# A change to a kernel

A Trainium2 kernel in raw Bass. Each change is traced through the code before it is run; then its result is given, and at the end why.

## The inputs

From the reference program:

~~~python
D_MODEL = 1024
BATCH = 1
SEQ = 512
DEPTH = 2
N_MIXERS = 2
N_HEADS = 16
A_LATENT = 128
A_VHEAD = 64
IDX_HEADS = 8
IDX_DIM = 64
TOPK_MAX = 256
Q_BLOCK = 128
B_KV_HEADS = 2
B_HEAD_DIM = 64
WINDOW = 128
D_FF = ((8 * D_MODEL + 3 * 256 - 1) // (3 * 256)) * 256
REL_BUCKETS = 32
REL_MAX_DIST = 128
EPS = 1e-6
A_SIZES = [N_HEADS * A_LATENT, A_LATENT, IDX_HEADS * IDX_DIM, IDX_DIM, IDX_HEADS]
A_IN = sum(A_SIZES)
B_SIZES = [N_HEADS * B_HEAD_DIM, B_KV_HEADS * B_HEAD_DIM, B_KV_HEADS * B_HEAD_DIM]
B_IN = sum(B_SIZES)
N_A_LAYERS = (DEPTH + 1) // 2
N_B_LAYERS = DEPTH // 2
kernel_name = "hybrid_dsa_swa_sink_t5bias_swiglu"
_drawn_inputs = setup_inputs
def setup_inputs(seed: int = 0) -> dict:
    key = jax.random.key(seed)
    ks = jax.random.split(key, 20)
    f = jnp.float32
    def w(k, shape, fan_in):
        return jax.random.normal(k, shape, f) * (fan_in ** -0.5)
    def gain(k, shape):
        return 1.0 + 0.02 * jax.random.normal(k, shape, f)
    return {
        "x": jax.random.normal(ks[0], (BATCH, SEQ, D_MODEL), f),
        "rel_bias": 0.5 * jax.random.normal(ks[1], (REL_BUCKETS, N_HEADS), f),
        "attn_norm": gain(ks[2], (DEPTH, D_MODEL)),
        "ffn_norm": gain(ks[3], (DEPTH, D_MODEL)),
        "final_norm": gain(ks[4], (D_MODEL,)),
        "a_w_in": w(ks[5], (N_A_LAYERS, D_MODEL, A_IN), D_MODEL),
        "a_latent_norm": gain(ks[6], (N_A_LAYERS, A_LATENT)),
        "a_w_uv": w(ks[7], (N_A_LAYERS, N_HEADS, A_LATENT, A_VHEAD), A_LATENT),
        "a_w_out": w(ks[8], (N_A_LAYERS, N_HEADS * A_VHEAD, D_MODEL), N_HEADS * A_VHEAD),
        "b_w_in": w(ks[9], (N_B_LAYERS, D_MODEL, B_IN), D_MODEL),
        "b_b_in": 0.02 * jax.random.normal(ks[10], (N_B_LAYERS, B_IN), f),
        "b_sinks": 0.5 * jax.random.normal(ks[11], (N_B_LAYERS, N_HEADS), f),
        "b_w_out": w(ks[12], (N_B_LAYERS, N_HEADS * B_HEAD_DIM, D_MODEL), N_HEADS * B_HEAD_DIM),
        "b_b_out": 0.02 * jax.random.normal(ks[13], (N_B_LAYERS, D_MODEL), f),
        "ffn_w_gate_up": w(ks[14], (DEPTH, D_MODEL, 2 * D_FF), D_MODEL),
        "ffn_w_down": w(ks[15], (DEPTH, D_FF, D_MODEL), D_FF),
    }
def setup_inputs(seed=0):
    import zlib
    import numpy as np
    out = dict(_drawn_inputs(seed))
    spreads = {}
    factors = {'ffn_norm': 2.842,
     'final_norm': 8.289,
     'a_latent_norm': 6.796,
     'b_b_in': 21.914,
     'b_sinks': 31.51,
     'b_b_out': 18.451}
    for name, (base, spread) in spreads.items():
        noise = np.random.default_rng([zlib.crc32(name.encode()), seed]).standard_normal(out[name].shape)
        drawn = base * np.exp(spread * noise) if base else spread * noise
        out[name] = __import__('jax').numpy.asarray(drawn.astype(out[name].dtype))
    for name, factor in factors.items():
        out[name] = (out[name] * factor).astype(out[name].dtype)
    return out
~~~

## The kernel

This version passes the check below. Parts that the changes do not touch are left out, as marked.

~~~python
from contextlib import ExitStack
import numpy as np
import concourse.bass as bass
from concourse import mybir
F32 = mybir.dt.float32
F32R = mybir.dt.float32r
ALU = mybir.AluOpType
ACT = mybir.ActivationFunctionType
P = 128
D = 1024
T = 512
DM = D // P
NB = T // P
FF = 2816
FT = FF // P
H = 16
R = 128
DH = 64
JI = 8
# ... lines 20 to 25 left out
OFF = [0, P, 3 * P, 6 * P]
CAUSAL = 10 * P
OFFB = [0, P, 3 * P, 5 * P]
# ... lines 29 to 32 left out
S_A1, S_A2, S_AO, S_F0, S_D0 = 0, 3, 11, 15, 37
# ... lines 34 to 67 left out
def trunk(nc, x_in, rel_bias, par_in, a_w_in, a_w_uv, a_w_out, b_w_in, b_sinks, b_w_out,
          w_gate_up, w_down, consts, bias_row, bias_toep, out):
    ctx = ExitStack()
    with ctx:
# ... lines 72 to 118 left out
        rsum = sb("rsum", [P, 2, NB], F32, am)
        rinv = sb("rinv", [P, 2, NB], F32, am)
# ... lines 121 to 126 left out
        qi_hi, qi_lo = oT_hi[:, 0:4, :], oT_lo[:, 0:4, :]
# ... lines 128 to 130 left out
        prob = (prob0[:, :], raw[:, 1, 0:CAUSAL])
        c_nrm = sq[:, 1, :]
        relu = q_all[:, 12:16, :]
# ... lines 134 to 171 left out
        ps = ctx.enter_context(nc.psum_tensor("ps", [P, 8, T], F32))
# ... lines 173 to 185 left out
        x_new = sem("x_new")
# ... lines 187 to 196 left out
        qi_h, qi_l = sem("qi_h"), sem("qi_l")
# ... lines 198 to 210 left out
        exp_done = sem("exp_done")
        rinv_done, nrm_done = sem("rinv_done"), sem("nrm_done")
# ... lines 213 to 244 left out
        def _(sp):
# ... lines 246 to 271 left out
            def feed_forward(layer, s_gu, s_d):
                w = w_gate_up[layer]
                with sp.Fori(0, FT // 2) as i:
                    for v in range(2):
                        slab(s_gu + v, i, two_halves(w, (2 * i + v) * P, (2 * i + v) * P + FF))
                with sp.Fori(0, DM) as m:
# ... lines 278 to 293 left out
            with sp.Fori(0, 4) as i:
                for v in range(2):
                    slab(S_A2 + v, i, wide(a_w_in[0], (2 * i + v) * 256))
# ... lines 297 to 308 left out
            for n in range(S_AO, S_AO + 2):
                slab(n, 0, wide(a_w_out[0], (n - S_AO) * 256))
            toep_in(2, 0)
            toep_in(3, 1)
            with sp.Fori(2, H // 2) as i:
# ... lines 314 to 319 left out
            for n in range(S_AO + 2, S_F0):
                slab(n, 0, wide(a_w_out[0], (n - S_AO) * 256))
# ... lines 322 to 361 left out
        def _(pool):
            def split_lo(n, it=0):
                for half in range(2):
                    pool.wait_ge(hi_done, 2 * n + half + 1 + 4 * it)
                    nc.gpsimd.tensor_tensor(pieces(w_lo, n)[half], pieces(raw, n)[half],
                                            pieces(w_hi, n)[half].bitcast(F32), ALU.subtract)\
                        .then_inc(lo_done, 1)
# ... lines 369 to 376 left out
            pool.wait_ge(tab_in, TAB)
            pool.wait_ge(set_up, 5)
            for i in range(1, NB):
                d = OFF[i] - P + i * P
                nc.gpsimd.tensor_tensor(work[:, d:d + P], work[:, d:d + P], causal, ALU.subtract)\
                    .then_inc(acc_zero, 1)
            for n in range(S_A2 + 2):
                split_lo(n)
            def q_part(h, par):
                n0 = held(pool, h + 1)
                pool.wait_ge(tab_in, TAB)
                pool.wait_ge(qh_done, n0)
                nc.gpsimd.tensor_tensor(q_lo[:, par, :], q_all[:, h, :],
                                        q_hi[:, par, :].bitcast(F32), ALU.subtract).then_inc(ql_done, 1)
            split_lo(S_A2 + 2)
            split_lo(S_A2 + 3)
            q_part(0, 0)
            q_part(1, 1)
            with pool.Fori(0, 2) as i:
                for v in range(2):
                    split_lo(S_A2 + 4 + v, i)
            split_lo(S_AO)
            def head(hh, it=0):
                h, par = hh + 2 * it, hh % 2
                if 2 <= hh < H:
                    q_part(h, par)
                if hh < H:
                    for i in range(NB):
                        n = (i + 1) * P
                        mask = causal if i == 0 else work[:, OFF[i] - P:OFF[i] - P + n]
                        if i == 0:
                            if hh == 0:
                                pool.wait_ge(c_tr, 1)
                            n0 = held(pool, 16 * (hh // 2 + 1 + it))
                            pool.wait_ge(tab_in, TAB)
                            pool.wait_ge(toep_full[par], n0)
                        if hh == 0 and i > 0:
                            pool.wait_ge(mask_done, i)
                        if hh > 0:
                            pool.wait_ge(neg_done, 4 * h - 3 + i)
                        nc.gpsimd.tensor_tensor(bm[:, OFF[i]:OFF[i] + n], toep[:, par, T - n:T], mask, ALU.add)\
                            .then_inc(bias_done, 1)
                if hh >= 3:
                    c0, p1 = (1 - par) * DH, 1 - par
                    pool.wait_ge(uvh_done, h - 2)
                    nc.gpsimd.tensor_tensor(uv_lo[:, p1, c0:c0 + DH], uv_raw[:, p1, :],
                                            uv_hi[:, p1, c0:c0 + DH].bitcast(F32), ALU.subtract)\
# ... lines 424 to 436 stand in the diff
                with pool.Fori(0, (FT - 2) // 2) as i:
                    for v in range(2):
                        split_lo(s_gu + 2 + v, i)
                split_lo(s_d)
                split_lo(s_d + 1)
                with pool.Fori(0, (2 * DM - 2) // 2) as i:
                    for v in range(2):
                        split_lo(s_d + 2 + v, i)
            feed_forward(S_F0, S_D0)
            split_lo(S_BK)
            split_lo(S_BK + 1)
            pool.wait_ge(unit_done, U_BK)
            nc.gpsimd.memset(v_hi[:, :, :, :].bitcast(F32), 0.0).then_inc(pad_done, 1)
            nc.gpsimd.memset(v_lo[:, :, :, :].bitcast(F32), 0.0).then_inc(pad_done, 1)
            split_lo(S_BQ + 1)
            for j in range(DM):
                par = j % 2
                pool.wait_ge(bqh_done, j + 1)
                nc.gpsimd.tensor_tensor(bq_lo[:, par, :], bq_raw[:, par, :],
                                        bq_hi[:, par, :].bitcast(F32), ALU.subtract).then_inc(bql_done, 1)
                for a in range(2):
                    if j >= 2:
                        pool.wait_ge(bneg_done, 8 * (j - 1))
                    pool.wait_ge(btoep_full[par], 32 * (j // 2 + 1))
                    nc.gpsimd.tensor_tensor(b_bm[:, par, a, :], b_toep[:, par, a, :], window, ALU.add)\
                        .then_inc(bbias_done, 1)
                if j % 2 == 0:
                    split_lo(S_BQ + 2 + j // 2)
            for n in range(S_BO + 2, S_F1 + 2):
                split_lo(n)
            feed_forward(S_F1, S_D1)
        @block.tensor
        def _(pe):
            def mm3(dst, wh, wl, xh, xl, start, stop, **kw):
                nc.tensor.matmul(dst, wh, xh, start=start, stop=False, **kw)
                nc.tensor.matmul(dst, wh, xl, start=False, stop=False, **kw)
                return nc.tensor.matmul(dst, wl, xh, start=False, stop=stop, **kw)
            def tile(dst, n, it, col, ncol, rhs_hi, rhs_lo, k0=0, nk=DM, start=True, stop=True):
                second = (CUT_DOWN if nk == KD else CUT_WIDE)[0] // ncol
                if S_BQ <= n < S_BO:
                    second = 1
                for k in range(nk):
                    if col == 0 and k in (0, second):
                        pe.wait_ge(lo_done, 2 * n + 1 + (k > 0 or second == 1) + 4 * it)
                    c = k * ncol + col
                    last = mm3(dst, w_hi[:, n % 2, c:c + P], w_lo[:, n % 2, c:c + P],
                               rhs_hi(k0 + k), rhs_lo(k0 + k), start and k == 0, stop and k == nk - 1)
                last.then_inc(unit_done, 1)
            def first_tiles(dst, n, e):
                for k in range(DM):
                    if k in (0, CUT_WIDE[0] // 256):
                        pe.wait_ge(lo_done, 2 * n + 1 + (k > 0))
                    pe.wait_ge(xlo_done, DM * e + k + 1)
                    for u in range(2):
                        c = k * 256 + u * P
                        last = mm3(dst[u], w_hi[:, n % 2, c:c + P], w_lo[:, n % 2, c:c + P],
                                   xh(k), xl(k), k == 0, k == DM - 1)
                        if k == DM - 1:
                            last.then_inc(unit_done, 1)
            def xh(k):
                return xs(xs_hi, k)
            def xl(k):
                return xs(xs_lo, k)
            def norm_sum(e):
                pe.wait_ge(ss_done, DM * (e + 1))
                nc.tensor.matmul(ps[:, 6, :], ones[:, :], ss[:, :], start=True, stop=True).then_inc(ss_sum, 1)
            pe.wait_ge(tab_in, TAB)
            pe.wait_ge(small_in, 16)
            nc.tensor.transpose(ps[:, 7, 0:59], par_rows, ident[0:59, 0:59]).then_inc(par_t, 1)
            for m in range(DM):
                if m == 0:
                    pe.wait_ge(x_in_s, 16 * NB)
                if m >= 4:
                    pe.wait_ge(x_new, m - 3)
                for t in range(NB):
                    last = nc.tensor.transpose(ps[:, m % 4, t * P:(t + 1) * P],
                                               x_tok[:, t, m * P:(m + 1) * P], ident)
                last.then_inc(x_tr, 1)
# ... lines 515 to 525 stand in the diff
            for i in range(1, NB):
                last = nc.tensor.transpose(ps[:, 7, i * JI:(i + 1) * JI], kw[DH:DH + JI, i * P:(i + 1) * P],
                                           ident[DH:DH + JI, DH:DH + JI])
            last.then_inc(w_tr, 1)
            pe.wait_ge(craw_done, 1)
# ... lines 531 to 537 stand in the diff
                pe.wait_ge(qa_done, h + 1)
                pe.wait_ge(lo_done, 2 * n + 2)
                for j in range(JI):
# ... lines 541 to 548 stand in the diff
                    last = mm3(ps[:, 4 + h % 2, :], w_hi[:, n % 2, c:c + P], w_lo[:, n % 2, c:c + P],
                               xh(j), xl(j), j == 0, j == DM - 1)
                last.then_inc(unit_done, 1)
            pe.wait_ge(csq_done, 1)
            nc.tensor.matmul(ps[:, 6, :], ones[:, :], sq[:, 0, :], start=True, stop=True).then_inc(css_sum, 1)
            pe.wait_ge(relu_done, 3 * JI)
            pe.wait_ge(qa_done, 4)
            tile(ps[:, 3, :], S_A2 + 1, 0, P, 256, xh, xl)
            pe.wait_ge(cn_done, 1)
            for s in range(NB):
                last = nc.tensor.transpose(ps[:, 7, s * P:(s + 1) * P], c_nrm[:, s * P:(s + 1) * P], ident)
            last.then_inc(c_tr, 1)
            with pe.Fori(0, 3) as i:
                for v in range(4):
                    pe.wait_ge(qa_done, 4 * i + v + 3)
                    tile(ps[:, v, :], S_A2 + 2 + v // 2, i, (v % 2) * P, 256, xh, xl)
            pe.wait_ge(cT_l, 1)
            pe.wait_ge(qa_done, H + 1)
            def out_first(s0, hi, lo, done, ks):
                for k in ks:
                    pe.wait_ge(done, k + 1)
                    pe.wait_ge(lo_done, 2 * s0 + 2)
                    for u in range(2):
                        c = k * 256 + u * P
                        last = mm3(ps[:, u, :], w_hi[:, s0 % 2, c:c + P], w_lo[:, s0 % 2, c:c + P],
                                   hi[:, k, :], lo[:, k, :], k == 0, k == DM - 1)
                        if k == DM - 1:
                            last.then_inc(unit_done, 1)
            def out_rest(s0, e, hi, lo):
                for m in range(2, DM):
                    if m >= 4:
                        pe.wait_ge(x_new, DM * e + m - 3)
                    tile(ps[:, m % 4, :], s0 + m // 2, 0, (m % 2) * P, 256,
                         lambda k: hi[:, k, :], lambda k: lo[:, k, :])
            def step(kk, it=0):
                k, par = kk + 2 * it, kk % 2
                if 2 <= kk < H + 2:
                    h = k - 2
                    if kk == 2:
                        pe.wait_ge(qa_done, H + 2)
                    pe.wait_ge(nrm_done, h + 1)
                    for s in range(NB):
                        b, c0 = ((3, 0), (4, 0), (5, 0), (5, 2 * P))[s]
                        if s < 3 and kk >= 3:
                            pe.wait_ge(ptl_done, 3 * h - 2 + s)
                        for i in range(s, NB):
                            last = nc.tensor.transpose(ps[:, b, c0 + (i - s) * P:c0 + (i - s + 1) * P],
                                                       prob[par][:, OFF[i] + s * P:OFF[i] + (s + 1) * P], ident)
                        if s != 2:
                            last.then_inc(pt_done, 1)
                if kk < H:
                    pe.wait_ge(ql_done, k + 1)
                    for b, rows in enumerate(((0, 1), (2,), (3,))):
                        if kk >= 1:
                            pe.wait_ge(neg_done, 4 * k - 2 + b)
                        for i in rows:
                            c0 = P if i == 1 else 0
                            n = (i + 1) * P
                            last = mm3(ps[:, b, c0:c0 + n], q_hi[:, par, i * P:(i + 1) * P],
                                       q_lo[:, par, i * P:(i + 1) * P], cT_hi[:, 0:n], cT_lo[:, 0:n],
                                       True, True)
                        last.then_inc(lg_done, 1)
                if 2 <= kk < H + 2:
                    h = k - 2
                    for s in range(NB):
# ... lines 614 to 621 left out
                        last = mm3(ps[:, 6, s * P:T], c_hi[:, s, :], c_lo[:, s, :],
                                   pt_hi[:, par, c0:c0 + n], pt_lo[:, par, c0:c0 + n], s == 0, s == NB - 1)
                    last.then_inc(o_done, 1)
                if 3 <= kk < H + 3:
                    h, p1 = k - 3, 1 - par
                    pe.wait_ge(ol_done, h + 1)
                    pe.wait_ge(uvl_done, h + 1)
                    if p1 == 0 and kk >= 5:
                        pe.wait_ge(oTl_done, (kk - 3) // 2 + it)
                    mm3(ps[:, 7, :], uv_hi[:, p1, :], uv_lo[:, p1, :], o_hi[:, p1, :], o_lo[:, p1, :],
                        p1 == 0, p1 == 1).then_inc(uv_done, 1)
            for kk in range(4):
                step(kk)
            with pe.Fori(0, 5) as i:
                step(4, i)
                step(5, i)
            for kk in range(14, H + 3):
                step(kk)
                if kk == H:
                    pe.wait_ge(neg_done, 4 * H)
                    out_first(S_AO, oT_hi, oT_lo, oTl_done, range(0, 3))
                if kk == H + 1:
                    out_first(S_AO, oT_hi, oT_lo, oTl_done, range(3, 6))
            out_first(S_AO, oT_hi, oT_lo, oTl_done, range(6, DM))
            def feed_forward(layer, e, s_gu, s_d):
# ... lines 647 to 651 left out
                pe.wait_ge(x_new, DM * e + 6)
                first_tiles((ps[:, 0, :], ps[:, 1, :]), s_gu, e)
                norm_sum(e)
                ff_tile(1)
                with pe.Fori(0, (FT - 2) // 2) as i:
                    ff_tile(2, i)
                    ff_tile(3, i)
                def down_tile(m, it):
                    pe.wait_ge(x_new, DM * (e + 1) + m - 1 + 2 * it)
# ... lines 661 to 665 left out
                def y_turn(m, it):
                    pe.wait_ge(y_done, m + 2 * it + 1)
                    pe.wait_ge(y_copied, m + 2 * it + 1)
                    for t in range(NB):
                        last = nc.tensor.transpose(ps[:, m % 2, t * P:(t + 1) * P],
                                                   y_t[:, m % 2, t * P:(t + 1) * P], ident)
                    last.then_inc(y_tr, 1)
                if layer == 0:
                    with pe.Fori(0, DM // 2) as i:
                        for v in range(2):
                            down_tile(v, i)
                else:
                    down_tile(0, 0)
                    with pe.Fori(0, DM // 2 - 1) as i:
# ... lines 680 to 685 left out
            out_rest(S_AO, 1, oT_hi, oT_lo)
            feed_forward(0, 1, S_F0, S_D0)
            first_tiles((ps[:, 0, :], ps[:, 1, :]), S_BK, 2)
            norm_sum(2)
# ... lines 690 to 692 left out
            for s in range(NB):
                last = nc.tensor.transpose(ps[:, 7, s * P:(s + 1) * P], kv[:, 1, s * P:(s + 1) * P], ident)
            last.then_inc(v_tr, 1)
            def b_project(u):
# ... lines 697 to 699 left out
                for k in range(DM):
                    c = k * 256 + (u % 2) * P
                    last = mm3(ps[:, 4, :], w_hi[:, n % 2, c:c + P], w_lo[:, n % 2, c:c + P],
                               xh(k), xl(k), k == 0, k == DM - 1)
                last.then_inc(unit_done, 1)
            def b_turn(h2, a, k):
                par = k % 2
                pe.wait_ge(bnrm_done, 2 * h2 + a + 1)
                for b in range(2):
                    if k >= 3 or a == 1:
                        pe.wait_ge(bptl_done, 4 * h2 + 2 * a - 1 + b)
                    for s in (2 * b, 2 * b + 1):
                        c0 = (s % 2) * 2 * P
                        own = OFFB[s] + (P if s else 0)
                        last = nc.tensor.transpose(ps[:, 5 + b, c0:c0 + P], b_prob[:, par, a, own:own + P], ident)
                        if s < NB - 1:
                            nxt = OFFB[s + 1]
                            last = nc.tensor.transpose(ps[:, 5 + b, c0 + P:c0 + 2 * P],
                                                       b_prob[:, par, a, nxt:nxt + P], ident)
                    last.then_inc(bpt_done, 1)
# ... lines 720 to 722 left out
            def b_step(k):
# ... lines 724 to 727 left out
                for a in range(2):
                    if k < DM:
# ... lines 730 to 732 left out
                        for b in range(2):
                            if k >= 1:
                                pe.wait_ge(bneg_done, 8 * (k - 1) + 4 * a + 2 * b + 2)
                            for i in (2 * b, 2 * b + 1):
# ... lines 737 to 739 left out
                                last = mm3(ps[:, 2 * a + b, c0:c0 + n], bq_hi[r, par, i * P:(i + 1) * P],
                                           bq_lo[r, par, i * P:(i + 1) * P], bk_hi[r, k0:k0 + n],
                                           bk_lo[r, k0:k0 + n], True, True)
                            last.then_inc(blg_done, 1)
# ... lines 744 to 747 left out
                if 2 <= k < DM + 2:
                    for a in range(2):
                        for s in range(NB):
# ... lines 751 to 757 left out
                            last = mm3(ps[:, 7, s * P:s * P + n], v_hi[:, a, s, :], v_lo[:, a, s, :],
                                       bpt_hi[:, a, s * 2 * P:s * 2 * P + n], bpt_lo[:, a, s * 2 * P:s * 2 * P + n],
                                       a == 0 and s == 0, a == 1 and s == NB - 1, skip_group_check=True)
                    last.then_inc(bo_done, 1)
# ... lines 762 to 773 left out
            for t in range(NB):
                last = nc.tensor.matmul(ps[:, 6, t:t + 1], ss[:, t * P:(t + 1) * P], ones[:, 0:1],
                                        start=True, stop=True)
            last.then_inc(ss_sum, 1)
        @block.scalar
        def _(act):
# ... lines 780 to 788 left out
            def split_after(m, it=0):
                split_hi(m + 2, it, units_through(m) + (1 if is_down(m) else 2) * 2 * it)
            def new_x(e, m, par, gain=None):
# ... lines 792 to 795 left out
                act.wait_ge(x_new, n0)
# ... lines 797 to 801 left out
                    act.wait_ge(ss_done, n1)
                nc.scalar.activation(sq[:, par, :], x[:, m, :], ACT.Square).then_inc(sq_done, 1)
            def xs_hi_m(m):
                return xs_hi[:, bass.ds(m * T, T)]
            def norm(e):
                act.wait_ge(ss_sum, e + 1)
                nc.scalar.activation(std[:, :], ps[:, 6, :], ACT.Sqrt, bias=eps[:, 0:1], scale=1.0 / D)\
                    .then_inc(std_done, 1)
            def load_table(func):
                nc.scalar.activation(spare[:, 0:1], eps[:, :], func)
            for t in (1, 3):
                act.dma_start(x_tok[:, t, :], x_in[0, t * P:(t + 1) * P, :]).then_inc(x_in_s, 16)
                if t == 1:
                    act.dma_start(par_rows, par_in).then_inc(small_in, 16)
            act.dma_start(hot, consts[0:BUCKETS, C_HOT:C_END]).then_inc(hot_in, 16)
            act.dma_start(rel_sb, rel_bias).then_inc(hot_in, 16)
            act.wait_ge(set_up, 4)
            load_table(ACT.Sqrt)
            act.wait_ge(par_done, 1)
            for m in range(DM):
                act.wait_ge(x_new, m + 1)
                nc.scalar.activation(xs_hi_m(m), x[:, m, :], ACT.Copy,
                                     scale=params[:, GAIN[0] + m:GAIN[0] + m + 1]).then_inc(xhi_done, 1)
                if m in (1, 3):
                    split_half(0, m // 2)
            split_hi(1)
            for m in range(DM):
                nc.scalar.activation(sq_first[:, m, :], x[:, m, :], ACT.Square).then_inc(sq_done, 1)
            norm(0)
            split_after(0)
            act.wait_ge(ki_dup, 1)
            nc.scalar.copy(ki_hi, ps[:, 4, :]).then_inc(ki_h, 1)
            for u in range(2):
                act.wait_ge(unit_done, u + 3)
                nc.scalar.copy(qi_hi[:, u, :], ps[:, 2 + u, :]).then_inc(qi_h, 1)
            split_after(1)
            for u in range(2):
                act.wait_ge(unit_done, u + 5)
                nc.scalar.copy(qi_hi[:, 2 + u, :], ps[:, u, :]).then_inc(qi_h, 1)
            split_after(2)
            act.wait_ge(craw_done, 1)
            act.wait_ge(ss_done, DM)
            nc.scalar.activation(sq[:, 0, :], c_raw, ACT.Square).then_inc(csq_done, 1)
            act.wait_ge(row_out, 16)
            for i in range(1, NB):
                for j in range(JI):
                    d = (i - 1) * JI + j
# ... lines 849 to 855 stand in the diff
            act.wait_ge(css_sum, 1)
            nc.scalar.activation(std[:, :], ps[:, 6, :], ACT.Sqrt, bias=eps[:, 0:1], scale=1.0 / R)\
                .then_inc(cstd_done, 1)
            load_table(ACT.Exp)
            act.wait_ge(cn_done, 1)
            nc.scalar.copy(cT_hi[:, :], c_nrm).then_inc(cT_h, 1)
            act.wait_ge(c_tr, 1)
            nc.scalar.copy(c_hi[:, :, :].rearrange("p a b -> p (a b)"), ps[:, 7, :]).then_inc(c_h, 1)
            def q_head(h, par):
                n0 = held(act, 3 * (h - 1))
                act.wait_ge(tab_in, TAB)
                if not (isinstance(h, int) and h < 2):
                    act.wait_ge(lg_done, n0)
                act.wait_ge(qa_done, h + 3 if isinstance(h, int) else H + 2)
                nc.scalar.copy(q_hi[:, par, :], q_all[:, h, :]).then_inc(qh_done, 1)
            def uv_head(h, par, it):
                n0 = held(act, 16 * (it + 1))
                n1 = held(act, h - 1)
                act.wait_ge(tab_in, TAB)
                act.wait_ge(uv_full[par], n0)
                if not (isinstance(h, int) and h < 2):
                    act.wait_ge(uv_done, n1)
                nc.scalar.copy(uv_hi[:, par, par * DH:(par + 1) * DH], uv_raw[:, par, :]).then_inc(uvh_done, 1)
            def step(kk, it=0):
                k, par = kk + 2 * it, kk % 2
                if 2 <= kk < H + 2:
                    h = k - 2
                    for b, (c0, n) in enumerate(((0, 4 * P), (4 * P, 3 * P), (7 * P, 3 * P))):
                        act.wait_ge(pt_done, 3 * h + b + 1)
                        nc.scalar.copy(pt_hi[:, par, c0:c0 + n], ps[:, 3 + b, 0:n]).then_inc(pth_done, 1)
                if 1 <= kk < H - 1:
                    q_head(k + 1, 1 - par)
                if 2 <= kk < H + 2:
                    uv_head(k - 2, par, (kk - 2) // 2 + it)
                if kk < H:
                    for i in range(NB):
                        n = (i + 1) * P
                        act.wait_ge(neg_done, 4 * k + i + 1)
                        nc.scalar.activation(prob[par][:, OFF[i]:OFF[i] + n], prob[par][:, OFF[i]:OFF[i] + n],
                                             ACT.Exp, bias=low[:, par, i:i + 1], scale=-1.0,
                                             accum_out=rsum[:, par, i:i + 1]).then_inc(exp_done, 1)
                if 2 <= kk < H + 2:
                    act.wait_ge(o_done, k - 1)
                    if kk >= 4:
                        act.wait_ge(uv_done, k - 3)
                    nc.scalar.copy(o_hi[:, par, :], ps[:, 6, :]).then_inc(oh_done, 1)
                if 3 <= kk < H + 3 and par == 0:
                    n0 = held(act, k - 2)
                    act.wait_ge(tab_in, TAB)
                    act.wait_ge(uv_done, n0)
                    nc.scalar.copy(oT_hi[:, (kk - 4) // 2 + it, :], ps[:, 7, :]).then_inc(oTh_done, 1)
# ... lines 907 to 915 stand in the diff
                step(4, i)
# ... lines 917 to 922 stand in the diff
                        split_after(s0 + v, i)
                        for u in range(2):
                            new_x(e, 2 * v + u + 4 * i, u, GAIN[e])
            def feed_forward(layer, e, s_gu, s_d):
                norm(e)
                load_table(ACT.Silu)
                def ff_tile(j, it=0):
                    split_after(s_gu + j, it)
                    t = FT * layer + j + 2 * it
                    act.wait_ge(gate_done, t + 1)
                    nc.scalar.activation(silu[:, :], gate[:, :], ACT.Silu).then_inc(silu_done, 1)
                    n0 = held(act, t + 1)
                    act.wait_ge(tab_in, TAB)
                    act.wait_ge(glu_done, n0)
                    nc.scalar.copy(act_hi[:, j + 2 * it, :], glu[:, j % 2, :]).then_inc(ah_done, 1)
                with act.Fori(0, (FT - 2) // 2) as i:
                    ff_tile(0, i)
                    ff_tile(1, i)
                ff_tile(FT - 2)
                ff_tile(FT - 1)
                load_table(ACT.Sqrt)
                def down_tile(m, it=0):
                    for c in range(2):
                        if s_d + 2 * m + c + 2 < S_END:
                            split_after(s_d + 2 * m + c, 2 * it)
                    if e + 1 < 4:
                        new_x(e + 1, m + 2 * it, m % 2, GAIN[e + 1])
                    else:
                        last_x(m, it)
                def last_x(m, it):
                    mm, par = m + 2 * it, m % 2
                    new_x(4, mm, par)
                    if m >= 2:
                        act.wait_ge(tab_in, TAB)
                        act.wait_ge(y_tr, mm - 1)
                    nc.scalar.activation(y_t[:, par, :], x[:, mm, :], ACT.Copy,
                                         scale=params[:, bass.ds(G_FINAL + mm, 1)]).then_inc(y_done, 1)
                    if m >= 1:
                        y_copy(mm - 1, 1 - par)
                if e + 1 < 4:
                    with act.Fori(0, (DM - 2) // 2) as i:
                        down_tile(0, i)
                        down_tile(1, i)
                else:
                    nc.scalar.copy(spare[:, 1:2], eps[:, :]).then_inc(y_copied, 2)
                    down_tile(0)
                    down_tile(1)
                    with act.Fori(0, (DM - 4) // 2) as i:
# ... lines 971 to 981 left out
            out_proj(S_AO, 1)
# ... lines 983 to 985 left out
            split_after(S_BK)
# ... lines 987 to 1012 left out
            split_after(S_BQ)
            b_bias(2)
            def b_step(k):
# ... lines 1016 to 1029 left out
                if k in (1, 3, 5):
                    split_after(S_BQ + (k + 1) // 2)
                for a in range(2):
                    if k < DM:
                        for i in range(NB):
                            n = P if i == 0 else 2 * P
                            at = b_prob[:, par, a, OFFB[i]:OFFB[i] + n]
                            act.wait_ge(bneg_done, 8 * k + 4 * a + i + 1)
                            nc.scalar.activation(at, at, ACT.Exp, bias=b_low[:, par, a, i:i + 1], scale=-1.0,
# ... lines 1039 to 1059 left out
        def _(dve):
            def lo_part(dst, src, hi, done):
                nc.vector.tensor_tensor(dst, src, hi, ALU.subtract).then_inc(done, 1)
            def new_x(e, m, par, gain=None):
                c = DM * e + m
                if gain is not None:
                    dve.wait_ge(xhi_done, c + 1)
                    nc.vector.scalar_tensor_tensor(xs_lo[:, bass.ds(m * T, T)], x[:, m, :],
                                                   params[:, bass.ds(gain + m, 1)],
                                                   xs_hi[:, bass.ds(m * T, T)].bitcast(F32),
                                                   ALU.mult, ALU.subtract).then_inc(xlo_done, 1)
# ... lines 1071 to 1074 left out
            def norm(e):
                dve.wait_ge(std_done, e + 1)
                nc.vector.reciprocal(rstd[:, :], std[:, :]).then_inc(rstd_done, 1)
# ... lines 1078 to 1080 left out
            nc.vector.memset(rsum[:, :, :], 0.0).then_inc(qa_done, 2)
# ... lines 1082 to 1085 left out
            for m in range(DM + 1):
                if m < DM:
                    dve.wait_ge(x_tr, m + 1)
                    nc.vector.tensor_copy(x[:, m, :], ps[:, m % 4, :]).then_inc(x_new, 1)
                if m >= 1:
                    dve.wait_ge(xhi_done, m)
                    nc.vector.scalar_tensor_tensor(xs_lo[:, (m - 1) * T:m * T], x[:, m - 1, :],
                                                   params[:, GAIN[0] + m - 1:GAIN[0] + m],
                                                   xs_hi[:, (m - 1) * T:m * T].bitcast(F32),
                                                   ALU.mult, ALU.subtract).then_inc(xlo_done, 1)
# ... lines 1096 to 1106 left out
            nc.vector.tensor_tensor(kw[0:DH, :], ps[0:DH, 0, :], rstd[0:DH, :], ALU.mult).then_inc(kw_done, 1)
            nc.vector.tensor_copy(kw[DH:DH + JI, :], ps[DH:DH + JI, 0, :]).then_inc(kw_done, 1)
            dve.wait_ge(unit_done, 2)
            nc.vector.tensor_tensor(c_raw, ps[:, 1, :], rstd[:, :], ALU.mult).then_inc(craw_done, 1)
# ... lines 1111 to 1115 left out
            for u in range(4):
                dve.wait_ge(qi_h, u + 1)
                lo_part(qi_lo[:, u, :], ps[:, (2, 3, 0, 1)[u], :], qi_hi[:, u, :].bitcast(F32), qi_l)
            def q_scale(h, bank):
                dve.wait_ge(unit_done, U_A2 + 1 + h)
                nc.vector.scalar_tensor_tensor(q_all[:, h, :], ps[:, bank, :], -float(R) ** -0.5, rstd[:, :],
                                               ALU.mult, ALU.mult).then_inc(qa_done, 1)
            def topk_round(r):
                for i in range(1, NB):
                    n0 = held(dve, 6 * r + 1)
                    dve.wait_ge(acc_done, 3 * JI)
                    dve.wait_ge(topk, n0)
                    nc.vector.max(top8[:, i - 1, :], work[:, OFF[i] - P:OFF[i] - P + (i + 1) * P])\
                        .then_inc(topk, 1)
                for i in range(1, NB):
                    row = work[:, OFF[i] - P:OFF[i] - P + (i + 1) * P]
                    n0 = held(dve, 6 * r + 1 + i)
                    dve.wait_ge(acc_done, 3 * JI)
                    dve.wait_ge(topk, n0)
                    nc.vector.match_replace(out=row, in_to_replace=top8[:, i - 1, :], in_values=row,
                                            imm_value=TAKEN).then_inc(topk, 1)
            dve.wait_ge(w_done, 1)
            dve.wait_ge(acc_zero, 3)
            dve.wait_ge(row_out, 16)
            for i in range(1, NB):
                n = (i + 1) * P
                row = work[:, OFF[i] - P:OFF[i] - P + n]
                for j in range(JI):
                    d = (i - 1) * JI + j
                    dve.wait_ge(relu_done, d + 1)
                    if j:
                        dve.wait_ge(acc_done, d)
                    nc.vector.scalar_tensor_tensor(row, relu[:, d % 4, 0:n], w_col[:, i - 1, j:j + 1], row,
                                                   ALU.mult, ALU.add).then_inc(acc_done, 1)
                q_scale(i - 1, 4 + (i - 1) % 2)
            dve.wait_ge(cstd_done, 1)
            nc.vector.reciprocal(std[:, :], std[:, :]).then_inc(crstd_done, 1)
            dve.wait_ge(crstd_done, 1)
            nc.vector.scalar_tensor_tensor(c_nrm, c_raw, params[:, G_LAT:G_LAT + 1], std[:, :],
                                           ALU.mult, ALU.mult).then_inc(cn_done, 1)
            dve.wait_ge(cT_h, 1)
            lo_part(cT_lo[:, :], c_nrm, cT_hi[:, :].bitcast(F32), cT_l)
            dve.wait_ge(c_h, 1)
            lo_part(c_lo[:, :, :].rearrange("p a b -> p (a b)"), ps[:, 7, :],
                    c_hi[:, :, :].rearrange("p a b -> p (a b)").bitcast(F32), c_l)
            for r in range(4):
                topk_round(r)
            with dve.Fori(0, 3) as it:
                for v in range(4):
                    q_scale(4 * it + v + 3, (v + 3) % 4)
                    topk_round(4 * it + v + 4)
            dve.wait_ge(topk, 6 * TOPK // 8 + 1)
            for i in range(1, NB):
                row = work[:, OFF[i] - P:OFF[i] - P + (i + 1) * P]
                nc.vector.tensor_scalar(row, row, TAKEN / 2, BIG, ALU.is_ge, ALU.mult).then_inc(mask_done, 1)
# ... lines 1171 to 1176 stand in the diff
                        dve.wait_ge(pth_done, 3 * h + b + 1)
                        lo_part(pt_lo[:, par, c0:c0 + n], ps[:, 3 + b, 0:n],
                                pt_hi[:, par, c0:c0 + n].bitcast(F32), ptl_done)
                if kk < H:
                    for i in range(NB):
                        n = (i + 1) * P
                        b, c0 = ((0, 0), (0, P), (1, 0), (2, 0))[i]
                        n0 = held(dve, 3 * k + b + 1)
                        n1 = held(dve, 4 * k + i + 1)
                        dve.wait_ge(mask_done, 3)
                        dve.wait_ge(lg_done, n0)
                        dve.wait_ge(bias_done, n1)
                        nc.vector.tensor_tensor_reduce(
# ... lines 1190 to 1206 stand in the diff
                if 3 <= kk < H + 3 and par == 0:
                    m = (kk - 4) // 2 + it
                    dve.wait_ge(oTh_done, m + 1)
                    lo_part(oT_lo[:, m, :], ps[:, 7, :], oT_hi[:, m, :].bitcast(F32), oTl_done)
            for kk in range(4):
                step(kk)
            with dve.Fori(0, 5) as i:
                step(4, i)
                step(5, i)
            for kk in range(14, H + 3):
                step(kk)
            def out_proj(u0, e, bias):
                with dve.Fori(0, 2) as i:
                    for v in range(4):
                        m = v + 4 * i
                        dve.wait_ge(unit_done, u0 + 1 + m)
                        if bias is None:
                            nc.vector.tensor_tensor(x[:, m, :], ps[:, v, :], x[:, m, :], ALU.add)\
                                .then_inc(x_new, 1)
                        else:
                            nc.vector.scalar_tensor_tensor(x[:, m, :], ps[:, v, :],
                                                           params[:, bass.ds(bias + m, 1)], x[:, m, :],
                                                           ALU.add, ALU.add).then_inc(x_new, 1)
                        new_x(e, m, v % 2, GAIN[e])
            def feed_forward(layer, e, u_gu, u_d):
                norm(e)
                def ff_tile(v, it):
                    t = FT * layer + v + 2 * it
                    b = 2 * v
                    dve.wait_ge(unit_done, u_gu + 2 * v + 1 + 4 * it)
                    if not (layer == 0 and isinstance(t, int) and t == 0):
                        dve.wait_ge(silu_done, t)
                    nc.vector.tensor_tensor(gate[:, :], ps[:, b, :], rstd[:, :], ALU.mult).then_inc(gate_done, 1)
                    dve.wait_ge(unit_done, u_gu + 2 * v + 2 + 4 * it)
                    nc.vector.tensor_tensor(up[:, :], ps[:, b + 1, :], rstd[:, :], ALU.mult).then_inc(up_done, 1)
                    dve.wait_ge(silu_done, t + 1)
                    dve.wait_ge(up_done, t + 1)
                    nc.vector.tensor_tensor(glu[:, v, :], silu[:, :], up[:, :], ALU.mult).then_inc(glu_done, 1)
                    dve.wait_ge(ah_done, t + 1)
                    nc.vector.tensor_tensor(act_lo[:, v + 2 * it, :], glu[:, v, :],
                                            act_hi[:, v + 2 * it, :].bitcast(F32), ALU.subtract)\
                        .then_inc(al_done, 1)
                ff_tile(0, 0)
                ff_tile(1, 0)
                with dve.Fori(1, FT // 2) as i:
                    ff_tile(0, i)
                    ff_tile(1, i)
                with dve.Fori(0, DM // 2) as i:
                    for v in range(2):
                        m = v + 2 * i
                        dve.wait_ge(unit_done, u_d + 2 + 2 * m)
                        nc.vector.tensor_tensor(x[:, m, :], ps[:, 4 + v, :], x[:, m, :], ALU.add)\
                            .then_inc(x_new, 1)
# ... lines 1260 to 1263 left out
            for a in range(2):
                dve.wait_ge(unit_done, U_BK + 1 + a)
                nc.vector.tensor_tensor(bq_raw[:, a, :], ps[:, a, :], rstd[:, :], ALU.mult).then_inc(kvr_done, 1)
            nc.vector.tensor_scalar(nq_bias[:, :], params[:, B_IN:B_IN + DM], -float(DH) ** -0.5, None, ALU.mult)\
                .then_inc(nqb_done, 1)
            dve.wait_ge(sink_in, 16)
            nc.vector.tensor_scalar(nsink[:, :], sink[:, :], -1.0, None, ALU.mult).then_inc(sink_done, 1)
# ... lines 1271 to 1273 left out
            def b_scale(u):
# ... lines 1275 to 1279 left out
                nc.vector.scalar_tensor_tensor(bq_raw[:, u % 2, :], ps[:, 2 + u if u < 2 else 4, :],
                                               -float(DH) ** -0.5, rstd[:, :], ALU.mult, ALU.mult)\
# ... lines 1282 to 1290 left out
            def b_step(k):
# ... lines 1292 to 1327 left out
                for a in range(2):
                    if 1 <= k < DM + 1:
                        p1 = 1 - par
                        dve.wait_ge(bsinkp_done, 2 * k - 1 + a)
                        nc.vector.tensor_tensor(b_rsum[:, p1, a, :], b_rsum[:, p1, a, :], b_sinkp[:, p1, a, :],
                                                ALU.add).then_inc(brs_done, 1)
                        dve.wait_ge(brs_done, 2 * k - 1 + a)
                        nc.vector.reciprocal(b_rinv[:, p1, a, :], b_rsum[:, p1, a, :]).then_inc(brinv_done, 1)
                        for i in range(NB):
# ... lines 1337 to 1339 left out
                            at = b_prob[:, p1, a, OFFB[i]:OFFB[i] + n]
                            last = nc.vector.tensor_scalar(at, at, b_rinv[:, p1, a, i:i + 1], None, ALU.mult)
                        last.then_inc(bnrm_done, 1)
# ... lines 1343 to 1352 left out
            nc.vector.reciprocal(rstd[:, 0:NB], std[:, 0:NB]).then_inc(rstd_done, 1)
            dve.wait_ge(rstd_done, 5)
            dve.wait_ge(y_copied, DM + 2)
            for t in (0, 2):
                nc.vector.tensor_scalar(y_tok[:, t, :], y_tok[:, t, :], rstd[:, t:t + 1], None, ALU.mult)\
# ... lines 1358 to 1383 left out
~~~

## The check

Each version is built for the chip and then run in the instruction-level simulator with its race detector on. The run must end, and the outputs must be finite and agree with the reference within bounds. A version can fail by a data race, a semaphore race, a deadlock, NaN or inf, wrong values, a read of memory that it has not written, or a refusal by the build. The simulator fills memory that was never written with NaN and refuses most reads of bytes that still belong to an earlier tile. The race detector takes semaphore waits and drains, with what follows from them, as order. Queue order serves between TensorE's matmuls and transposes, except in the row-tile case below; on another engine it does not order a compute instruction's write after an earlier compute instruction's read, whatever the distance. It also counts as data races, when nothing orders them, two engines on one PSUM bank and 32-partition quadrant, reads included; two matmuls from different row tiles of one tiling mode into one bank and quadrant; and two Pool instructions in which different Q7 cores both read or both write the same 16 partitions, the cores being counted from each operand's start partition. A wait on an engine's compute instruction covers its earlier compute instructions. Most reads of SBUF or PSUM bytes last written under another tensor's name are refused, padding included.

## Change 1, to the kernel above

~~~diff
--- before.py
+++ after.py
@@ -424,13 +424,13 @@
                         .then_inc(uvl_done, 1)
             for hh in range(4):
                 head(hh)
-                if hh == 1:
-                    split_lo(S_AO + 1)
             with pool.Fori(0, (H - 4) // 2) as i:
                 head(4, i)
                 head(5, i)
             for hh in range(H, H + 3):
                 head(hh)
+                if hh == H:
+                    split_lo(S_AO + 1)
             for n in range(S_AO + 2, S_F0 + 2):
                 split_lo(n)
             def feed_forward(s_gu, s_d):
@@ -515,11 +515,11 @@
             pe.wait_ge(hot_in, 32)
             nc.tensor.matmul(ps[0:H, 5, :], rel_sb, hot[:, 0:T], start=True, stop=True).then_inc(g_mm, 1)
             nc.tensor.matmul(ps[0:H, 4, 0:GLEN - T], rel_sb, hot[:, T:GLEN], start=True, stop=True).then_inc(g_mm, 1)
-            pe.wait_ge(x_new, DM)
+            pe.wait_ge(x_new, 6)
             first_tiles((ps[:, 0, :], ps[:, 1, :]), 0, 0)
             pe.wait_ge(set_up, 3)
+            norm_sum(0)
             tile(ps[:, 2, :], 1, 0, 0, 256, xh, xl)
-            norm_sum(0)
             tile(ps[:, 3, :], 1, 0, P, 256, xh, xl)
             pe.wait_ge(kw_done, 2)
             nc.tensor.matmul(ps[:, 4, :], dup, kw[0:DH, :], start=True, stop=True).then_inc(ki_dup, 1)
@@ -531,7 +531,6 @@
             tile(ps[:, 0, :], 2, 0, 0, 256, xh, xl)
             tile(ps[:, 1, :], 2, 0, P, 256, xh, xl)
             pe.wait_ge(ki_l, 1)
-            pe.wait_ge(qi_l, 4)
             for i in range(1, NB):
                 h = i - 1
                 n = S_A2 + h // 2
@@ -541,8 +540,10 @@
                     d = h * JI + j
                     if d >= 4:
                         pe.wait_ge(relu_done, d - 3)
+                    if d < 4:
+                        pe.wait_ge(qi_l, d + 1)
                     r = slice(DH * (j % 2), DH * (j % 2) + DH)
-                    mm3(ps[:, d % 4, 0:(i + 1) * P], qi_hi[r, j // 2, i * P:(i + 1) * P],
+                    mm3(ps[:, (d + 2) % 4, 0:(i + 1) * P], qi_hi[r, j // 2, i * P:(i + 1) * P],
                         qi_lo[r, j // 2, i * P:(i + 1) * P], ki_hi[r, 0:(i + 1) * P],
                         ki_lo[r, 0:(i + 1) * P], True, True).then_inc(dots, 1)
                     c = j * 256 + (h % 2) * P
@@ -849,7 +850,7 @@
                     act.wait_ge(dots, d + 1)
                     if d >= 4:
                         act.wait_ge(acc_done, d - 3)
-                    nc.scalar.activation(relu[:, d % 4, 0:(i + 1) * P], ps[:, d % 4, 0:(i + 1) * P],
+                    nc.scalar.activation(relu[:, d % 4, 0:(i + 1) * P], ps[:, (d + 2) % 4, 0:(i + 1) * P],
                                          ACT.Relu).then_inc(relu_done, 1)
                 if i == 2:
                     split_after(S_A2)
@@ -907,9 +908,10 @@
             split_after(S_A2 + 1)
             q_head(0, 0)
             q_head(1, 1)
-            with act.Fori(0, 3) as i:
+            with act.Fori(0, 2) as i:
                 split_after(S_A2 + 2, i)
                 split_after(S_A2 + 3, i)
+            split_after(S_A2 + 6)
             for kk in range(4):
                 step(kk)
             with act.Fori(0, 5) as i:
@@ -917,6 +919,8 @@
                 step(5, i)
             for kk in range(14, H + 3):
                 step(kk)
+                if kk == H - 1:
+                    split_after(S_A2 + 7)
             def out_proj(s0, e):
                 with act.Fori(0, 2) as i:
                     for v in range(2):
@@ -1171,6 +1175,19 @@
             q_scale(H - 1, 3)
             def step(kk, it=0):
                 k, par = kk + 2 * it, kk % 2
+                def normalise():
+                    p1 = 1 - par
+                    dve.wait_ge(exp_done, 4 * k)
+                    nc.vector.reciprocal(rinv[:, p1, :], rsum[:, p1, :]).then_inc(rinv_done, 1)
+                    for i in range(NB):
+                        n = (i + 1) * P
+                        if i == 0:
+                            dve.wait_ge(rinv_done, k)
+                        at = prob[p1][:, OFF[i]:OFF[i] + n]
+                        last = nc.vector.tensor_scalar(at, at, rinv[:, p1, i:i + 1], None, ALU.mult)
+                    last.then_inc(nrm_done, 1)
+                if kk == 1:
+                    normalise()
                 if 2 <= kk < H + 2:
                     h = k - 2
                     for b, (c0, n) in enumerate(((0, 4 * P), (4 * P, 3 * P), (7 * P, 3 * P))):
@@ -1190,17 +1207,8 @@
                             out=prob[par][:, OFF[i]:OFF[i] + n], in0=ps[:, b, c0:c0 + n],
                             in1=bm[:, OFF[i]:OFF[i] + n], scale=1.0, scalar=3e38, op0=ALU.add, op1=ALU.min,
                             accum_out=low[:, par, i:i + 1]).then_inc(neg_done, 1)
-                if 1 <= kk < H + 1:
-                    p1 = 1 - par
-                    dve.wait_ge(exp_done, 4 * k)
-                    nc.vector.reciprocal(rinv[:, p1, :], rsum[:, p1, :]).then_inc(rinv_done, 1)
-                    for i in range(NB):
-                        n = (i + 1) * P
-                        if i == 0:
-                            dve.wait_ge(rinv_done, k)
-                        at = prob[p1][:, OFF[i]:OFF[i] + n]
-                        last = nc.vector.tensor_scalar(at, at, rinv[:, p1, i:i + 1], None, ALU.mult)
-                    last.then_inc(nrm_done, 1)
+                if 2 <= kk < H + 1:
+                    normalise()
                 if 2 <= kk < H + 2:
                     dve.wait_ge(oh_done, k - 1)
                     lo_part(o_lo[:, par, :], ps[:, 6, :], o_hi[:, par, :].bitcast(F32), ol_done)
~~~

### Trace

1. The diff in order.
 - Pool: `split_lo(S_AO + 1)` (slab 12, slot 0) moves from after head(1) to after head(16).
 - PE start: `x_new` wait drops from 8 to 6; `norm_sum(0)` (bank 6) moves ahead of the slab 1 tile in bank 2.
 - PE dots: the single `qi_l` wait of 4 becomes `qi_l >= d + 1` for d < 4; the bank becomes (d+2)%4.
 - ACT relu: reads bank (d+2)%4.
 - ACT splits: the loop of three trips becomes two, plus `split_after(S_A2 + 6)`; `split_after(S_A2 + 7)` moves to after step(15).
 - DVE: `normalise` for kk == 1 runs before head 1's negation; for kk 2..16 it keeps its place.

2. Do the slab numbers still line up? S_A2 = 3 and `split_after(m)` performs `split_hi(m + 2)`. The old loop covered m = 5..10, hence slabs 7..12. The new loop gives m = 5,6,7,8 (slabs 7..10), then m = 9 (slab 11), and m = 10 (slab 12) later. Pool does 7..10 in its two-trip loop, 11 by `split_lo(S_AO)`, 12 after head(16), then 13 onward. Order is 11, 12, 13 on both engines, so the counts `hi_done` 2n+half+1 and `lo_done` 2n+2 keep their meaning: slab 12 is 25 and 26. If each earlier slab counts two units, the loop's wait was 12+4*it for m = 5; trip 2 gave 20, which is units through 9. The helper's body is left out, but its printed use for later slabs has the same form.

3. Can the late split starve someone? Pool's split_lo(12) waits `hi_done` 25. ACT raises it after step(15), which needs `pt_done`, `neg_done`, `o_done` and `uv_done` of heads up to 15. Pool head(16) waits `uvh_done` 14, raised by ACT `uv_head(13)` inside step(15). PE's `out_first` wants `lo_done` 24 only, slab 11. Slab 12 is first wanted in `out_rest` at m = 2, after step(18), and Pool's head(17) and head(18) wait only for ACT steps 16 and 17. SP has already issued slab 12, then the toep loads; a load of slab 14 into slot 0 comes after those. No cycle appears in the printed waits.

4. Is slab 12 overwritten while it sits longer in staging? `prob[1]` is `raw[:, 1, 0:CAUSAL]`, whereas slab 12 is even and sits in slot 0. Slab 11 is the one in slot 1: its lo split still precedes head(0) on Pool, and DVE's first write to prob[1] waits for `bias_done` of head 1, which covers it. Other aliases of raw slot 0 would be in left-out lines; none is printed. The old contents of `w_hi` slot 0 (slab 10) are released by the unit wait, since PE finished its reads and had itself waited for Pool's lo split. `w_lo` slot 0 follows through `hi_done`.

5. PE start. With `x_new >= 6`, DVE has copied m = 4 (bank 0) and m = 5 (bank 1), the two banks `first_tiles` writes. DVE may still read banks 2 and 3 for m = 6, 7; those are other banks. Does the tile into bank 2 start too early? `first_tiles` at k = 7 waits `xlo_done` 8, which DVE raises after the copy of m = 7 in its own stream, so bank 2 and bank 3 are free. For xs_hi(k), the wait on `xlo_done` k+1 includes `xhi_done` k+1.

6. `norm_sum(0)` earlier: it reads `ones` after `set_up` 3 and `ss` after `ss_done` 8. ACT's squares come after split_hi(1) and wait on no unit in the printed lines. The producer of `ss` is left out, but its inputs are those squares, and nothing shown ties it to slab 1's tile. ACT reads bank 6 under `ss_sum`; the next bank 6 write waits `csq_done`, later on ACT. That closes.

7. Dots. The qi units went u0 to bank 2, u1 to bank 3, u2 to bank 0, u3 to bank 1, by DVE's `(2, 3, 0, 1)[u]`. Trace i = 1:
 - d=0: bank 2, reads qi 0, waits `qi_l` 1, which is u0 read out of bank 2.
 - d=1: bank 3, reads qi 0, waits 2: u1 read out.
 - d=2: bank 0, reads qi 1, waits 3: u2 read out.
 - d=3: bank 1, reads qi 1, waits 4: u3 read out.
 - d=4: bank 2, reads qi 2, waits `relu_done` 1, the relu that read bank 2.
 ACT's hi copy of each bank precedes DVE's lo part through `qi_h`. At d = 23 the bank is 1 and `relu_done` 20 means relu 19, bank 1, is complete. The Trainium skill warns that two engines on one bank and quadrant collide, reads included; each pair here has a wait between.

8. Interleaved q tile at h = 0 writes bank 4 after only `qi_l` 1. Bank 4's readers were ACT's ki_hi copy and the ki lo part, closed by `ki_l` 1. At h = 1, bank 5 comes after `qi_l` 4. At h = 2, bank 4 again waits `qa_done` 3: memset 2 plus q_scale(0). After the loop PE waits `relu_done` 24 before bank 3.

9. Does relu write q_all slots 12..15 too early now? ACT reaches relu after its own four qi_hi copies and `row_out`. The DVE work possibly still open is the lo parts of u2, u3, which write qi_lo in oT_lo and read qi_hi. ACT and DVE index the new and old slots consistently: `relu[:, d % 4]` is unchanged on both sides.

10. DVE kk = 1: k = 1, p1 = 0. It waits `exp_done` 4, from ACT step(0), which needs `neg_done` 1..4 from DVE step(0). No dependency on head 1. The reciprocal raises `rinv_done` to 1, waited as k = 1; `nrm_done` becomes 1. At kk = 2 the wait is 8, after head 2's negation; the last, kk = 16, waits 64 and `rinv_done` 16. The condition `2 <= kk < H + 1` plus kk == 1 gives the same sixteen calls. Looped kk = 4, 5 take the second branch.

11. Reuse after the move: ACT writes rsum slot 0 for head 2 after `neg_done` 9, issued later on DVE than the reciprocal, so covered. DVE writes prob[0] for head 2 after `lg_done` 7, behind PE's transposes in step(2). The same-engine reciprocal to multiply keeps its `rinv_done` wait, which the Trainium skill requires, since a DRAIN does not protect a dependent scalar read.

12. Weighing: the riskiest new access is the dot product writing bank 0 at d = 2 while qi unit 2 is being evacuated; `pe.wait_ge(qi_l, d + 1)` with the rotated bank closes it. What remains is unseen aliasing of slot 0 and the unseen helper bodies. No fault is met on the printed lines, so the forecast is a pass.

Verdict before the run: it passes the check (chance of passing: 87 in 100).

### Result

The version passed the check.

## Why change 1 passed

A near version failed with a data race:

~~~text
PsumBankConflict: PSUM bank conflict (core 0): PE WRITE(ps) and the earlier DVE READ(ps) both use PSUM bank 0, partitions 0-31, and nothing orders them: the earlier instruction is DVE instruction #39 and engine PE is only synchronized with DVE instructions through #37.
Prior Instruction I-5810 : DVE TensorTensor wait:S[qi_h]>=3 out=[dt.float32r@oT_lo_set+1024:[[4096, 128], [1, 512]]] in=[dt.float32@ps_set:[[4096, 128], [1, 512]], dt.float32@oT_hi_set+1024:[[4096, 128], [1, 512]]] op=AluOpType.subtract  update:S[qi_l]++1
[cut]
~~~

From that version to this one:

~~~diff
--- before.py
+++ after.py
@@ -541,8 +541,8 @@
                     if d >= 4:
                         pe.wait_ge(relu_done, d - 3)
-                    if i == 1 and j % 2 == 0:
-                        pe.wait_ge(qi_l, j // 2 + 1)
+                    if d < 4:
+                        pe.wait_ge(qi_l, d + 1)
                     r = slice(DH * (j % 2), DH * (j % 2) + DH)
-                    mm3(ps[:, d % 4, 0:(i + 1) * P], qi_hi[r, j // 2, i * P:(i + 1) * P],
+                    mm3(ps[:, (d + 2) % 4, 0:(i + 1) * P], qi_hi[r, j // 2, i * P:(i + 1) * P],
                         qi_lo[r, j // 2, i * P:(i + 1) * P], ki_hi[r, 0:(i + 1) * P],
                         ki_lo[r, 0:(i + 1) * P], True, True).then_inc(dots, 1)
@@ -851,5 +851,5 @@
                     if d >= 4:
                         act.wait_ge(acc_done, d - 3)
-                    nc.scalar.activation(relu[:, d % 4, 0:(i + 1) * P], ps[:, d % 4, 0:(i + 1) * P],
+                    nc.scalar.activation(relu[:, d % 4, 0:(i + 1) * P], ps[:, (d + 2) % 4, 0:(i + 1) * P],
                                          ACT.Relu).then_inc(relu_done, 1)
                 if i == 2:
~~~

The place most easily broken is the first four index dot products, where the single wait for `qi_l` 4 became one wait per dot. DVE still evacuates the qi tiles from `ps[:, (2, 3, 0, 1)[u], :]`. With the bank `(d + 2) % 4`, dot d writes exactly the bank that held unit d: 2, 3, 0, 1. `pe.wait_ge(qi_l, d + 1)` means that the lo part of that unit has read its bank, and `qi_h` orders ACT's copy before it. From d = 4 on, `relu_done >= d - 3` frees the bank, because ACT's read is rotated too.

The near version kept bank `d % 4` and waited `j // 2 + 1`. Its d = 0 dot wrote bank 0 after `qi_l` 1, while unit 2 still sat there. The message names DVE #39 with `S[qi_h]>=3` and `oT_lo_set+1024`, which is unit 2, and says that PE is synchronized only through #37, unit 0. The PE instruction is cut from the message, so the d = 0 dot is the likely one.

The deciding rule is one engine at a time per PSUM bank and quadrant, reads included. It comes from the message and from the Trainium skill's PSUM page.

On a chip. No chip run of this version is shown, and a pass in the simulator leaves that open.

The trace in hindsight. The forecast was right. Step 7 decided it: its banks and counts recount correctly, including d = 23 in bank 1 with `relu_done` 20.

Step 9 is false in "The DVE work possibly still open is the lo parts of u2, u3". Relu 0 waits for `dots` 1, whose matmul waited only for `qi_l` 1, so the lo parts of u1, u2 and u3 may all be open. The conclusion survives, since those lo parts read `ps` and `qi_hi` and write `qi_lo`, none of which relu writes.

Steps 2, 4 and 6 rest partly on left-out lines: the split helper's unit counts, other users of the slot 0 staging, and the producer of `ss`. The passing run settles these for the checker.

To carry over. When one wait covering several PSUM evacuations is split into per-tile waits, list for each new write which tile last held its bank, and check that the wait count reaches that tile's last reader and not merely the operand being read. If the bank mapping is rotated, rotate the consumer's read as well.
